# A change to a kernel

A Trainium2 kernel in Tile for eight cores. Each change is traced through the code before it is run; then its result is given, and at the end why.

## The inputs

From the reference program:

~~~python
D_MODEL = 1024
BATCH = 1
SEQ = 256
DEPTH = 1
CHUNK = 64
MEM_LEN = 256
POOL_GROUPS = 4
POOL_WIDTH = 512
POOL_GROUP_DIM = POOL_WIDTH // POOL_GROUPS
POOL_WINDOWS = (2, 4, 8, 16)
CONV_WIDTH = 512
DW_WIDTH = 31
ATTN_HEADS = 4
ATTN_HEAD_DIM = 128
ATTN_WIDTH = ATTN_HEADS * ATTN_HEAD_DIM
N_BRANCH = 3
COL_POOL = POOL_WIDTH
COL_CONV = COL_POOL + 2 * CONV_WIDTH
COL_Q = COL_CONV + ATTN_WIDTH
IN_COLS = COL_Q + N_BRANCH * D_MODEL
N_EXPERTS = 32
TOP_K = 4
D_FF = D_MODEL
SWIGLU_LIMIT = 7.0
SWIGLU_ALPHA = 1.702
MOE_BLOCK = 256
LN_EPS = 1e-5
DEEPNORM_ALPHA = (2.0 * DEPTH) ** 0.25
DEEPNORM_BETA = (8.0 * DEPTH) ** -0.25
kernel_name = "hybrid_pool_conv_memattn_moe_deepnorm"
_first_inputs = setup_float32
_narrow_inputs = setup_float32
~~~

## The kernel

This version passes the check below. Parts that the changes do not touch are left out, as marked.

~~~python
import concourse.bass as bass
from concourse import mybir
from concourse.masks import make_identity
E8 = ("core_a", "core_b", "hbm")
BF = mybir.dt.bfloat16
F32 = mybir.dt.float32
F16 = mybir.dt.float16
ALU = mybir.AluOpType
ACT = mybir.ActivationFunctionType
AX = mybir.AxisListType
G = [list(range(8))]
ALPHA = 2.0 ** 0.25
EPS = 1e-5
CAP = 128
def input_shard_spec():
    return {
        "pool_proj": (None, None, E8),
        "conv_dw": (None, None, E8),
        "conv_dw_b": (None, E8),
        "conv_pw": (None, None, E8),
        "conv_pw_b": (None, E8),
        "attn_o": (None, None, E8),
# ... lines 23 to 28 left out
def kernel(tc, ins, outs):
    nc = tc.nc
    out = outs[0]
    V, S, P, T, SP = nc.vector, nc.scalar, nc.gpsimd, nc.tensor, nc.sync
    I = {k: v[0] if len(v.shape) > 1 and v.shape[0] == 1 else v for k, v in ins.items()}
    pid_sp = SP.partition_id()
    pid_act = S.partition_id()
    pid_dve = V.partition_id()
    from contextlib import ExitStack
    with ExitStack() as es:
        cst = es.enter_context(tc.sbuf_pool(name="cst", bufs=1))
        wpool_ = es.enter_context(tc.sbuf_pool(name="wst", bufs=19))
        psum = es.enter_context(tc.psum_pool(name="psum", bufs=8))
        def ps(shape, dt=F32, name="ps"):
            return psum.tile(shape, dt, tag="ps", name=name)
        evP = cst.tile([64, 8, 256], BF, name="evP")
        evC = cst.tile([128, 8, 128], F32, name="evC")
        evO = cst.tile([128, 8, 128], F16, name="evO")
        r2 = cst.tile([128, 2, 1024], BF, name="r2")
        X = cst.tile([128, 2, 1024], F16, name="X")
        GA = cst.tile([128, 2, 32], F32, name="GA")
        yr = [cst.tile([128, 2, 256], BF, name=f"yr{q}") for q in range(4)]
        fin = cst.tile([128, 2, 1024], BF, name="fin")
        cc = es.enter_context(
            tc.collective(
                replica_groups=G,
                shared_outs=[evP[:], evC[:], evO[:], r2[:], X[:], GA[:], fin[:]] + [t[:] for t in yr],
                sems=11,
            )
        )
        identf = cst.tile([128, 128], F32, name="identf")
        make_identity(nc, identf[:])
        ident = cst.tile([128, 128], BF, name="ident")
        V.tensor_copy(ident[:], identf[:])
        ident16 = cst.tile([128, 128], F16, name="ident16")
        V.tensor_copy(ident16[:], identf[:])
        ones_bf = cst.tile([128, 128], BF, name="ones_bf")
        V.memset(ones_bf[:], 1.0)
        nhalf = cst.tile([128, 4], F32, name="nhalf")
        V.memset(nhalf[:], -0.5)
        id64 = cst.tile([128, 64], F32, name="id64")
        V.tensor_reduce(out=id64[:], in_=identf[:].rearrange("p (a c) -> p c a", c=64), axis=AX.X, op=ALU.add)
        zsel = cst.tile([128, 240], BF, name="zsel")
        t32 = cst.tile([128, 32], F32, name="t32")
        blk = cst.tile([128, 4, 32], F32, name="blk")
        bones = cst.tile([128, 128], BF, name="bones")
        qsel = cst.tile([4, 4, 32], BF, name="qsel")
        utri = cst.tile([128, 128], BF, name="utri")
        iota_r = cst.tile([128, 128], F32, name="iota_r")
        def late_constants():
            V.memset(zsel[:], 0.0)
            with nc.allow_low_precision("0/1 values"):
                V.tensor_reduce(out=zsel[:, 112:128], in_=identf[:].rearrange("p (r i) -> p i r", i=16), axis=AX.X, op=ALU.add)
            V.tensor_reduce(out=t32[:], in_=identf[:].rearrange("p (q t) -> p t q", t=32), axis=AX.X, op=ALU.add)
            V.tensor_scalar(out=blk[:], in0=t32[:].unsqueeze(1).broadcast_to([128, 4, 32]), scalar1=1.0 / 1024, scalar2=None, op0=ALU.mult)
            V.memset(bones[:], 0.0)
            V.memset(bones[0:64, 0:64], 1.0 / 512)
            V.memset(bones[64:128, 64:128], 1.0 / 512)
            V.tensor_copy(qsel[:], identf[0:4, 0:4].unsqueeze(2).broadcast_to([4, 4, 32]))
            P.memset(utri[:], 1.0)
            P.affine_select(out=utri[:], in_=utri[:], pattern=[[1, 128]], compare_op=ALU.is_gt, fill=0.0, base=0, channel_multiplier=-1)
            P.iota(iota_r[:], pattern=[[1, 128]], base=0, channel_multiplier=0, allow_small_or_imprecise_dtypes=True)
        def sel_qh(q, h):
            off = 32 * q + 16 * h
            return zsel[:, 112 - off : 240 - off]
        VT = cst.tile([128, 128], F32, name="VT")
        VB = cst.tile([128, 41], F32, name="VB")
        vs = cst.tile([128, 8], F32, name="vs")
        vecs = cst.tile([128, 5, 256], F32, name="vecs")
        rbias = cst.tile([32, 32], F32, name="rbias")
        rw = cst.tile([128, 8, 32], F32, name="rw")
        bdn = cst.tile([4, 1024], BF, name="bdn")
        xr2 = cst.tile([128, 256], F32, name="xr2")
        def ln_quadrant(pool, z, s12, g_i, tag):
            pst = ps([128, 2])
            T.matmul(pst[:], lhsT=blk[:].rearrange("p a b -> p (a b)"), rhs=s12[:], start=True, stop=True)
            mv = pool.tile([128, 4], F32, name="mv" + tag)
            V.tensor_copy(mv[:, 0:2], pst[:])
            V.tensor_tensor(out=mv[:, 2:3], in0=mv[:, 0:1], in1=mv[:, 0:1], op=ALU.mult)
            V.scalar_tensor_tensor(out=mv[:, 2:3], in0=mv[:, 1:2], scalar=EPS, in1=mv[:, 2:3], op0=ALU.add, op1=ALU.subtract)
            P.tensor_tensor(out=mv[:, 3:4], in0=mv[:, 2:3], in1=nhalf[:, 0:1], op=ALU.pow)
            xn = pool.tile([128, 256], F32, name="xn" + tag)
            V.tensor_scalar(out=xn[:], in0=z[:], scalar1=mv[:, 0:1], scalar2=mv[:, 3:4], op0=ALU.subtract, op1=ALU.mult)
            V.tensor_tensor(out=xn[:], in0=xn[:], in1=vecs[:, g_i, :], op=ALU.mult)
            return xn
        with tc.sbuf_pool(name="p1", bufs=1) as p1:
            w_in = I["w_in"]
            xs = p1.tile([128, 2, 1024], BF, name="xs")
            for tt in range(2):
                SP.dma_start(out=xs[:, tt, :], in_=I["x"][128 * tt : 128 * (tt + 1), :])
            def row(ap, n):
                return ap.rearrange("(r f) -> r f", f=n)
            b_in = I["b_in"]
            vb = p1.tile([41, 64], BF, name="vb")
            S.dma_start(out=vb[0:24, :], in_=row(b_in[0:1536], 64))
            S.dma_start(out=vb[24:32, :], in_=row(I["conv_ln_g"], 64))
            S.dma_start(out=vb[32:40, :], in_=row(I["conv_ln_b"], 64))
            S.dma_start(out=vb[40:41, :], in_=row(I["conv_dw_b"], 64))
            cdw = p1.tile([31, 64], BF, name="cdw")
            S.dma_start(out=cdw[:], in_=I["conv_dw"])
            va = p1.tile([128, 128], BF, name="va")
            P.memset(va[:], 0.0)
            S.dma_start(out=va[0:40, :], in_=row(b_in, 128))
            S.dma_start(out=va[40:41, :], in_=row(I["conv_pw_b"], 128))
            S.dma_start(out=va[41:45, :], in_=row(I["pool_scale"], 128))
            S.dma_start(out=va[45:53, :], in_=row(ins["mem_ln_g"][:], 128))
            S.dma_start(out=va[53:61, :], in_=row(ins["mem_ln_b"][:], 128))
            S.dma_start(out=va[64:128, :], in_=I["exp_up_b"].rearrange("e (m f) -> (e m) f", f=128))
            def wcols(off, n, name):
                t = p1.tile([128, 8, n], BF, name=name)
                SP.dma_start(out=t[:], in_=w_in[:, bass.ds(off, n)].rearrange("(k p) f -> p k f", p=128))
                return t
            wcg = wcols(pid_sp * 64 + 1024, 64, "wcg")
            wca = wcols(pid_sp * 64 + 512, 64, "wca")
            mems = p1.tile([128, 2, 1024], BF, tag="t1", name="mems")
            for tt in range(2):
                SP.dma_start(out=mems[:, tt, :], in_=I["mem"][128 * tt : 128 * (tt + 1), :])
            wpool = wcols(pid_sp * 64, 64, "wpool")
            wk = p1.tile([128, 8, 128], BF, name="wk")
            SP.dma_start(out=wk[:], in_=I["w_kv"][:, bass.ds((pid_sp // 2) * 128, 128)].rearrange("(k p) f -> p k f", p=128))
            wq = wcols((pid_sp // 2) * 128 + 1536, 128, "wq")
            wv = p1.tile([128, 8, 128], BF, name="wv")
            SP.dma_start(out=wv[:], in_=I["w_kv"][:, bass.ds((pid_sp // 2) * 128 + 512, 128)].rearrange("(k p) f -> p k f", p=128))
            wg = [wcols(pid_sp * 128 + 2048 + 1024 * b, 128, f"wg{b}") for b in range(3)]
            poolw = p1.tile([128, 4, 128], BF, name="poolw")
            SP.dma_start(out=poolw[:], in_=I["pool_w"].rearrange("g c d -> c g d"))
            proj = p1.tile([128, 4, 128], BF, name="proj")
            SP.dma_start(out=proj[:], in_=I["pool_proj"].rearrange("(g d) f -> d g f", d=128))
            cpw = p1.tile([128, 8, 128], BF, name="cpw")
            for d in range(2):
                SP.dma_start(out=cpw[64 * d : 64 * d + 64], in_=I["conv_pw"].rearrange("(r c) f -> c r f", c=64))
            ao = p1.tile([128, 4, 128], BF, name="ao")
            SP.dma_start(out=ao[:], in_=I["attn_o"].rearrange("(h d) f -> d h f", d=128))
            wo = p1.tile([128, 1024], BF, name="wo")
            SP.dma_start(out=wo[:], in_=I["w_out"])
            rwb = p1.tile([128, 8, 32], BF, name="rwb")
            P.dma_start(out=rwb[:], in_=I["router_w"].rearrange("(k p) e -> p k e", p=128))
            rows5 = p1.tile([4, 5, 256], BF, name="rows5")
            for i, nme in enumerate(["b_out", "ln1_g", "ln1_b", "ln2_g", "ln2_b"]):
                P.dma_start(out=rows5[:, i, :], in_=row(I[nme], 256))
            rbr = p1.tile([1, 32], BF, name="rbr")
            P.dma_start(out=rbr[:], in_=row(I["router_b"], 32))
            P.dma_start(out=bdn[:], in_=I["exp_down_b"])
            stream = []
            def sdma(o, i):
                d = SP.dma_start(out=o, in_=i)
                if len(stream) >= 5:
                    tc.add_manual_dep(
                        d.ins, stream[-5].ins.name,
                        mybir.DependencyInfo(mybir.DependencyClass.Sync, mybir.DependencyReason.DATA),
                        reason="pace the weight stream",
                    )
                stream.append(d)
            wup = []
            for e in range(4):
                wup.append([])
                for k in range(8):
                    t = wpool_.tile([128, 2048], BF, tag="w", name="wup")
                    for c in range(2):
                        sdma(t[:, 1024 * c : 1024 * c + 1024], I["exp_up"][e, 128 * k : 128 * (k + 1), 1024 * c : 1024 * c + 1024])
                    wup[e].append(t)
            wdn = {}
            for q in range(4):
                for e in range(4):
                    t = wpool_.tile([128, 8, 256], BF, tag="w", name="wdn")
# ... lines 194 to 196 left out
            wz = p1.tile([128, 512], BF, tag="csq", name="wz")
            V.memset(wz[:], 0.0)
            pwz = ps([128, 512])
            for i in range(14):
                T.matmul(pwz[:], lhsT=wz[:, 0:128], rhs=wz[:], start=True, stop=True)
            vb2 = p1.tile([41, 2, 64], BF, name="vb2")
            V.tensor_copy(vb2[:], vb[:].unsqueeze(1).broadcast_to([41, 2, 64]))
            cdw2 = p1.tile([31, 2, 64], BF, name="cdw2")
            V.tensor_copy(cdw2[:], cdw[:].unsqueeze(1).broadcast_to([31, 2, 64]))
            pv = ps([128, 80], BF)
            T.transpose(pv[:, 0:41], vb2[:].rearrange("r a f -> r (a f)"), ident[0:41, 0:41])
            T.transpose(pv[:, 48:79], cdw2[:].rearrange("r a f -> r (a f)"), ident[0:31, 0:31])
            V.tensor_copy(VB[:], pv[:, 0:41])
            V.tensor_copy(vs[:, 4:6].unsqueeze(2), VB[:, 8:24].rearrange("p (b r) -> p b r", r=8)[:, :, bass.ds(pid_dve, 1)])
            V.tensor_scalar(out=vs[:, 6:7], in0=vs[:, 5:6], scalar1=0.5, scalar2=None, op0=ALU.mult)
            hlb = p1.tile([128, 2, 8], F32, name="hlb")
            V.tensor_scalar(out=hlb[:].rearrange("p a r -> p (a r)"), in0=VB[:, 24:40], scalar1=0.5, scalar2=None, op0=ALU.mult)
            wcol = p1.tile([128, 16], F32, name="wcol")
            V.memset(wcol[:], 0.0)
            V.tensor_scalar(out=wcol[0:64, :], in0=pv[0:64, 48:79:2], scalar1=0.5, scalar2=None, op0=ALU.mult)
            V.tensor_scalar(out=wcol[64:128, 0:15], in0=pv[64:128, 49:79:2], scalar1=0.5, scalar2=None, op0=ALU.mult)
            dg = p1.tile([128, 16, 2, 64], BF, name="dg")
            for d, eng in ((0, V), (1, P)):
                eng.tensor_tensor(
                    out=dg[:, :, d, :],
                    in0=id64[:].unsqueeze(1).broadcast_to([128, 16, 64]),
                    in1=wcol[:].unsqueeze(2).broadcast_to([128, 16, 64]),
                    op=ALU.mult,
                )
            idx = p1.tile([128, 2, 256], F32, name="idx")
            P.iota(idx[:], pattern=[[-128, 2], [1, 256]], base=0, channel_multiplier=-1, allow_small_or_imprecise_dtypes=True)
            cnt = p1.tile([128, 256], F32, name="cnt")
            P.iota(cnt[:], pattern=[[1, 256]], base=1, channel_multiplier=0, allow_small_or_imprecise_dtypes=True)
            xT = p1.tile([128, 8, 256], BF, name="xT")
            def transpose_in(src, dst, evac, dt, idn):
                for kk in range(4):
                    pt = ps([128, 2, 2, 128], dt, name="pt")
                    for a in range(2):
                        for tt in range(2):
                            T.transpose(pt[:, a, tt, :], src[:, tt, 128 * (2 * kk + a) : 128 * (2 * kk + a) + 128], idn[:])
                    evac(kk, pt)
            def evac_x(kk, pt):
                o = xT[:, 2 * kk : 2 * kk + 2, :]
                i = pt[:].rearrange("p a t f -> p a (t f)")
                if kk % 2 == 0:
                    V.tensor_copy(o, i)
                else:
                    S.copy(o, i)
            transpose_in(xs, xT, evac_x, BF, ident)
            wca2 = p1.tile([128, 8, 2, 64], BF, tag="t4", name="wca2")
            wcg2 = p1.tile([128, 8, 2, 64], BF, tag="t5", name="wcg2")
            V.tensor_copy(wcg2[:], wcg[:].unsqueeze(2).broadcast_to([128, 8, 2, 64]))
            S.copy(wca2[:], wca[:].unsqueeze(2).broadcast_to([128, 8, 2, 64]))
            pa, pg = ps([128, 256]), ps([128, 256])
            for k in range(8):
                T.matmul(pg[:], lhsT=wcg2[:, k].rearrange("p a c -> p (a c)"), rhs=xT[:, k, :], start=k == 0, stop=k == 7)
            for k in range(8):
                T.matmul(pa[:], lhsT=wca2[:, k].rearrange("p a c -> p (a c)"), rhs=xT[:, k, :], start=k == 0, stop=k == 7)
            tg = p1.tile([128, 256], F32, name="tg")
            S.activation(tg[:], pg[:], ACT.Tanh, bias=vs[:, 6:7], scale=0.5)
            av = p1.tile([128, 256], F32, name="av")
            V.tensor_scalar(out=av[:], in0=pa[:], scalar1=vs[:, 4:5], scalar2=None, op0=ALU.add)
            hst = p1.tile([128, 288], BF, name="hst")
            V.memset(hst[:], 0.0)
# ... lines 261 to 265 left out
            mineC = p1.tile([128, 128], F32, name="mineC")
            V.tensor_scalar(out=mineC[0:64], in0=pcv[0:64, 0:128], scalar1=VB[0:64, 40:41], scalar2=None, op0=ALU.add)
            V.tensor_scalar(out=mineC[64:128], in0=pcv[64:128, 128:256], scalar1=VB[64:128, 40:41], scalar2=None, op0=ALU.add)
            cc.remote_dma_broadcast_einops(evC[:], mineC[:], remote_sem=cc.sems[0], repeat="R p f -> S p R f")
            cc.wait_inc(cc.sems[0], 16, acquire=[evC[:]])
            pva = ps([128, 128], BF)
            T.transpose(pva[:], va[:], ident[:])
# ... lines 273 to 275 left out
            hb = p1.tile([128, 3], F32, name="hb")
            V.tensor_scalar(out=hb[:], in0=vs[:, 1:4], scalar1=0.5, scalar2=None, op0=ALU.mult)
            mst = p1.tile([128, 2, 2, 6], F32, name="mst")
            mmv = p1.tile([128, 2, 2], F32, name="mmv")
# ... lines 280 to 283 left out
            mrs = p1.tile([128, 2], F32, name="mrs")
            V.tensor_scalar(out=mrs[:], in0=mmv[:, :, 1], scalar1=EPS, scalar2=None, op0=ALU.add)
            P.tensor_tensor(out=mrs[:], in0=mrs[:], in1=nhalf[:, 0:2], op=ALU.pow)
            mn = p1.tile([128, 2, 1024], F16, tag="t2", name="mn")
            for tt in range(2):
                V.tensor_scalar(out=mn[:, tt, :], in0=mems[:, tt, :], scalar1=mmv[:, tt, 0:1], scalar2=mrs[:, tt : tt + 1], op0=ALU.subtract, op1=ALU.mult)
            mT = p1.tile([128, 8, 256], F16, tag="t3", name="mT")
            def evac_m(kk, pt):
                for a in range(2):
                    k = 2 * kk + a
                    i = pt[:, a].rearrange("p t f -> p (t f)")
                    if a == 0:
                        V.tensor_scalar(out=mT[:, k, :], in0=i, scalar1=VT[:, 45 + k : 46 + k], scalar2=VT[:, 53 + k : 54 + k], op0=ALU.mult, op1=ALU.add)
                    else:
                        S.activation(mT[:, k, :], i, ACT.Identity, bias=VT[:, 53 + k : 54 + k], scale=VT[:, 45 + k : 46 + k])
            transpose_in(mn, mT, evac_m, F16, ident16)
            wtab = p1.tile([128, 4], F32, name="wtab")
            for g in range(4):
                V.memset(wtab[:, g : g + 1], float(2 ** (g + 1)))
            win = p1.tile([128, 1], F32, name="win")
            V.tensor_copy(win[:], wtab[:, bass.ds(pid_dve // 2, 1)])
            V.tensor_scalar(out=cnt[:], in0=cnt[:], scalar1=win[:, 0:1], scalar2=None, op0=ALU.min)
            inv = p1.tile([128, 256], F32, name="inv")
            V.reciprocal(inv[:], cnt[:])
            bandf = p1.tile([128, 2, 256], F32, tag="t6", name="bandf")
            V.tensor_scalar(out=bandf[:], in0=idx[:], scalar1=win[:, 0:1], scalar2=None, op0=ALU.is_lt)
            V.scalar_tensor_tensor(out=bandf[:], in0=idx[:], scalar=0.0, in1=bandf[:], op0=ALU.is_ge, op1=ALU.mult)
            V.scalar_tensor_tensor(out=idx[:], in0=idx[:], scalar=0.0, in1=cnt[:].unsqueeze(1).broadcast_to([128, 2, 256]), op0=ALU.is_equal, op1=ALU.mult)
            nband = p1.tile([128, 2, 256], BF, name="nband")
            V.tensor_tensor(out=nband[:], in0=bandf[:], in1=idx[:], op=ALU.subtract)
            rsel = p1.tile([24, 128], BF, name="rsel")
            V.tensor_copy(rsel[:], ident[0:24, bass.ds(pid_dve, 1)].broadcast_to([24, 128]))
            pu = ps([128, 2, 64])
            for tt in range(2):
                for k in range(8):
                    T.matmul(pu[:, tt, :], lhsT=xT[:, k, 128 * tt : 128 * tt + 128], rhs=wpool[:, k, :], start=k == 0, stop=False)
                T.matmul(pu[:, tt, :], lhsT=rsel[:], rhs=vb[0:24, :], start=False, stop=True)
            uh = p1.tile([128, 2, 2, 64], BF, name="uh")
            S.copy(uh[:, 0], pu[:])
            V.tensor_tensor(out=uh[:, 1], in0=pu[:], in1=uh[:, 0], op=ALU.subtract)
            pp = ps([64, 256])
            for a in range(2):
                for st in range(2):
                    T.matmul(pp[:], lhsT=uh[:, a, st, :], rhs=nband[:, st, :], start=(a, st) == (0, 0), stop=(a, st) == (1, 1))
            mineP = p1.tile([64, 256], BF, name="mineP")
            V.tensor_tensor(out=mineP[:], in0=pp[:], in1=inv[0:64, :], op=ALU.mult)
            cc.remote_dma_broadcast_einops(evP[:], mineP[:], remote_sem=cc.sems[1], repeat="R p f -> S p R f")
            cc.wait_inc(cc.sems[1], 16, acquire=[evP[:]])
            pk = ps([128, 256])
            for k in range(8):
                T.matmul(pk[:], lhsT=wk[:, k, :], rhs=mT[:, k, :], start=k == 0, stop=k == 7)
            kT = p1.tile([128, 256], F32, name="kT")
            S.copy(kT[:], pk[:])
            pvv = ps([128, 2, 128])
            for mt in range(2):
                for k in range(8):
                    T.matmul(pvv[:, mt, :], lhsT=mT[:, k, 128 * mt : 128 * mt + 128], rhs=wv[:, k, :], start=k == 0, stop=k == 7)
            vv = p1.tile([128, 2, 128], F16, name="vv")
# ... lines 342 to 345 left out
            qT = p1.tile([128, 128], F32, name="qT")
# ... lines 347 to 349 left out
            sm = p1.tile([128, 4], F32, name="sm")
            V.tensor_reduce(out=sm[:, 0:1], in_=psc[:], axis=AX.X, op=ALU.max)
            V.tensor_scalar(out=sm[:, 1:2], in0=sm[:, 0:1], scalar1=-(128.0 ** -0.5), scalar2=None, op0=ALU.mult)
            pe = p1.tile([128, 256], F32, name="pe")
            S.activation(pe[:], psc[:], ACT.Exp, bias=sm[:, 1:2], scale=128.0 ** -0.5, accum_out=sm[:, 2:3])
            V.reciprocal(sm[:, 3:4], sm[:, 2:3])
            pb = p1.tile([128, 256], F16, name="pb")
# ... lines 357 to 360 left out
            pT = p1.tile([128, 2, 128], F16, name="pT")
# ... lines 362 to 365 left out
            mineO = p1.tile([128, 128], F16, name="mineO")
# ... lines 367 to 370 left out
            gt = p1.tile([128, 3, 256], F32, name="gt")
            for b in range(3):
                pgt = ps([128, 256])
                for k in range(8):
                    T.matmul(pgt[:], lhsT=wg[b][:, k, :], rhs=xT[:, k, :], start=k == 0, stop=k == 7)
                S.activation(gt[:, b, :], pgt[:], ACT.Tanh, bias=hb[:, b : b + 1], scale=0.5)
            pwt = ps([128, 4, 128], BF)
            for g in range(4):
                T.transpose(pwt[:, g, :], poolw[:, g, :], ident[:])
            wT = p1.tile([128, 4, 128], F16, name="wT")
            for g in range(4):
                V.tensor_scalar(out=wT[:, g, :], in0=pwt[:, g, :], scalar1=VT[:, 41 + g : 42 + g], scalar2=None, op0=ALU.mult)
            pf = p1.tile([64, 8, 128], F16, name="pf")
            for a in range(2):
                ppf = ps([64, 4, 128])
                for r in range(4):
                    R = 4 * a + r
# ... lines 388 to 398 left out
            zx = p1.tile([128, 240], BF, name="zx")
# ... lines 400 to 402 left out
            for q in range(4):
                for h in range(2):
                    off = 32 * q + 16 * h
                    T.matmul(pxo[:], lhsT=zx[:, 112 - off : 240 - off], rhs=xs[:, h, 256 * q : 256 * q + 256], start=(q, h) == (0, 0), stop=(q, h) == (3, 1))
            xr = p1.tile([128, 256], F32, name="xr")
            V.scalar_tensor_tensor(out=xr[:], in0=pxo[:], scalar=ALPHA, in1=vecs[:, 0, :], op0=ALU.mult, op1=ALU.add)
            ebf = p1.tile([128, 8, 128], BF, tag="t4", name="ebf")
            V.tensor_copy(ebf[:, 0:4], evC[:, 0:4])
            S.copy(ebf[:, 4:8], evC[:, 4:8])
            pmn = ps([128, 128])
            for r in range(8):
                T.matmul(pmn[:], lhsT=bones[:], rhs=ebf[:, r, :], start=r == 0, stop=r == 7)
            cd = p1.tile([128, 8, 128], F32, tag="t2", name="cd")
            csq = p1.tile([128, 8, 128], BF, tag="csq", name="csq")
            for a in range(2):
                s_ = slice(4 * a, 4 * a + 4)
                V.tensor_tensor(out=cd[:, s_], in0=evC[:, s_], in1=pmn[:].unsqueeze(1).broadcast_to([128, 4, 128]), op=ALU.subtract)
                S.activation(csq[:, s_], cd[:, s_], ACT.Square)
            pvr = ps([128, 2])
            for r in range(8):
                T.matmul(pvr[:], lhsT=csq[:, r, :], rhs=bones[:, 0:128:64], start=r == 0, stop=r == 7)
            crs = p1.tile([128, 2], F32, name="crs")
            V.tensor_scalar(out=crs[:], in0=pvr[:], scalar1=EPS, scalar2=None, op0=ALU.add)
            P.tensor_tensor(out=crs[:], in0=crs[:], in1=nhalf[:, 0:2], op=ALU.pow)
            crb = p1.tile([128, 2, 64], F32, name="crb")
            V.tensor_copy(crb[:], crs[:].unsqueeze(2).broadcast_to([128, 2, 64]))
            prs = ps([128, 128])
            T.matmul(prs[:], lhsT=crb[:].rearrange("p a c -> p (a c)"), rhs=identf[:], start=True, stop=True)
            cg = p1.tile([128, 8, 128], F32, tag="t3", name="cg")
            ct = p1.tile([128, 8, 128], F32, tag="t1", name="ct")
            cs = p1.tile([128, 8, 128], F16, tag="t5", name="cs")
            for a in range(2):
                s_ = slice(4 * a, 4 * a + 4)
                V.tensor_tensor(out=cd[:, s_], in0=cd[:, s_], in1=prs[:].unsqueeze(1).broadcast_to([128, 4, 128]), op=ALU.mult)
                for r in range(4 * a, 4 * a + 4):
                    S.activation(ct[:, r, :], cd[:, r, :], ACT.Tanh, bias=hlb[:, 1, r : r + 1], scale=hlb[:, 0, r : r + 1])
                    V.tensor_scalar(out=cg[:, r, :], in0=cd[:, r, :], scalar1=VB[:, 24 + r : 25 + r], scalar2=VB[:, 32 + r : 33 + r], op0=ALU.mult, op1=ALU.add)
                V.scalar_tensor_tensor(out=cs[:, s_], in0=ct[:, s_], scalar=1.0, in1=cg[:, s_], op0=ALU.add, op1=ALU.mult)
# ... lines 441 to 443 left out
            for h in range(4):
                T.matmul(pya[:], lhsT=ao[:, h, :], rhs=evO[:, 2 * h : 2 * h + 2, :].rearrange("p a f -> p (a f)"), start=h == 0, stop=h == 3)
            yc = p1.tile([128, 256], F32, name="yc")
            for hf in range(2):
# ... lines 448 to 451 left out
            m0 = p1.tile([128, 256], F32, name="m0")
            V.scalar_tensor_tensor(out=m0[:], in0=gt[:, 0, :], scalar=1.0, in1=pyp[:], op0=ALU.add, op1=ALU.mult)
            m2 = p1.tile([128, 256], F32, name="m2")
            V.scalar_tensor_tensor(out=m2[:], in0=gt[:, 2, :], scalar=1.0, in1=pya[:], op0=ALU.add, op1=ALU.mult)
            V.tensor_tensor(out=m0[:], in0=m0[:], in1=m2[:], op=ALU.add)
            m1 = p1.tile([128, 256], F32, name="m1")
            V.scalar_tensor_tensor(out=m1[:], in0=gt[:, 1, :], scalar=1.0, in1=yc[:], op0=ALU.add, op1=ALU.mult)
            mg = p1.tile([128, 256], BF, name="mg")
            V.tensor_tensor(out=mg[:], in0=m0[:], in1=m1[:], op=ALU.add)
            part = p1.tile([128, 2, 1024], BF, tag="xs", name="part")
# ... lines 462 to 478 left out
            z1 = p1.tile([128, 256], F32, name="z1")
            s12 = p1.tile([128, 2], F32, name="s12")
            V.scalar_tensor_tensor(out=z1[:], in0=pz[:], scalar=1.0, in1=xr[:], op0=ALU.mult, op1=ALU.add, accum_out=s12[:, 0:1])
            zsq = p1.tile([128, 256], F32, name="zsq")
            S.activation(zsq[:], z1[:], ACT.Square, accum_out=s12[:, 1:2])
            xn = ln_quadrant(p1, z1, s12, 1, "1")
            x1 = p1.tile([128, 256], F32, name="x1")
            V.tensor_tensor(out=x1[:], in0=xn[:], in1=vecs[:, 2, :], op=ALU.add)
            x1b = p1.tile([128, 256], F16, name="x1b")
# ... lines 488 to 498 left out
            x1T = p1.tile([128, 2, 128], F32, name="x1T")
# ... lines 500 to 504 left out
            lg = p1.tile([32, 32], F32, name="lg")
            V.tensor_tensor(out=lg[:], in0=pl[:], in1=rbias[:], op=ALU.add)
            m8 = p1.tile([32, 8], F32, name="m8")
            V.max(out=m8[:], in_=lg[:])
            nm = p1.tile([32, 4], F32, name="nm")
            V.tensor_scalar(out=nm[:, 0:1], in0=m8[:, 0:1], scalar1=-1.0, scalar2=None, op0=ALU.mult)
            ex = p1.tile([32, 32], F32, name="ex")
            S.activation(ex[:], lg[:], ACT.Exp, bias=nm[:, 0:1])
            ge = p1.tile([32, 32], F32, name="ge")
# ... lines 514 to 518 left out
        with tc.sbuf_pool(name="p2", bufs=1) as p2, tc.sbuf_pool(name="p2b", bufs=2) as p2b:
            gl = p2.tile([128, 2, 4], F32, name="gl")
            V.tensor_copy(gl[:], GA[:, :, bass.ds(pid_dve * 4, 4)])
            hg = p2.tile([128, 2, 4], F32, name="hg")
            V.tensor_scalar(out=hg[:], in0=gl[:], scalar1=0.5, scalar2=None, op0=ALU.mult)
            glb = p2.tile([128, 2, 4], BF, name="glb")
            V.tensor_copy(glb[:], gl[:])
            mk = p2.tile([128, 2, 4], BF, name="mk")
# ... lines 527 to 531 left out
            pos = p2.tile([128, 2, 4], F32, name="pos")
            V.scalar_tensor_tensor(out=pos[:], in0=ppos[:], scalar=1.0, in1=mk[:], op0=ALU.add, op1=ALU.mult)
            V.tensor_scalar(out=pos[:], in0=pos[:], scalar1=-1.0, scalar2=None, op0=ALU.add)
            sel = p2.tile([128, 2, 4, CAP], F16, name="sel")
            sg = p2.tile([128, 2, 4, CAP], BF, name="sg")
# ... lines 537 to 539 left out
            sgT = p2.tile([128, 4, 256], BF, name="sgT")
# ... lines 541 to 543 left out
            glT = p2.tile([4, 2, 128], BF, name="glT")
            V.tensor_copy(glT[:], pgl[:])
            acts = []
            for e in range(4):
                XeT = p2b.tile([128, 8, CAP], F16, name="XeT")
# ... lines 549 to 558 left out
                g_ = p2b.tile([128, 8, CAP], F32, name="g_")
                l_ = p2b.tile([128, 8, CAP], F16, name="l_")
# ... lines 561 to 573 left out
                th = p2b.tile([128, 8, CAP], F16, name="th")
# ... lines 575 to 577 left out
                ac = p2.tile([128, 8, CAP], F16, name=f"ac{e}")
# ... lines 579 to 586 left out
            for q in range(4):
                ysb = []
                for e in range(4):
# ... lines 590 to 592 left out
                    yb = p2b.tile([128, 256], BF, name=f"yb{e}")
# ... lines 594 to 600 left out
                ysend = p2b.tile([128, 2, 256], BF, name="ysend")
# ... lines 602 to 609 left out
            z2 = p2.tile([128, 256], F32, name="z2")
            s12b = p2.tile([128, 2], F32, name="s12b")
            V.scalar_tensor_tensor(out=z2[:], in0=pz2[:], scalar=1.0, in1=xr2[:], op0=ALU.mult, op1=ALU.add, accum_out=s12b[:, 0:1])
            zs2 = p2.tile([128, 256], F32, name="zs2")
            S.activation(zs2[:], z2[:], ACT.Square, accum_out=s12b[:, 1:2])
            xn2 = ln_quadrant(p2, z2, s12b, 3, "2")
            ob = p2.tile([128, 256], BF, name="ob")
# ... lines 617 to 625 left out
~~~

## The check

Each version is built for the chip and then run in the instruction-level simulator with its race detector on. The run must end, and the outputs must be finite and agree with the reference within bounds. A version can fail by a data race, a semaphore race, a deadlock, NaN or inf, wrong values, a read of memory that it has not written, or a refusal by the build. The simulator fills memory that was never written with NaN and refuses most reads of bytes that still belong to an earlier tile. Tile gives a tile its slot at its first write; tiles of one tag take their slots in the order in which the code first writes them, while other ready work may be reordered; a deadlock over slots is found when the kernel is built.

## Change 1, to the kernel above

~~~diff
--- before.py
+++ after.py
@@ -56,12 +56,12 @@
                 sems=11,
             )
         )
+        ident = cst.tile([128, 128], BF, name="ident")
+        make_identity(nc, ident[:])
         identf = cst.tile([128, 128], F32, name="identf")
         make_identity(nc, identf[:])
-        ident = cst.tile([128, 128], BF, name="ident")
-        V.tensor_copy(ident[:], identf[:])
         ident16 = cst.tile([128, 128], F16, name="ident16")
-        V.tensor_copy(ident16[:], identf[:])
+        make_identity(nc, ident16[:])
         ones_bf = cst.tile([128, 128], BF, name="ones_bf")
         V.memset(ones_bf[:], 1.0)
         nhalf = cst.tile([128, 4], F32, name="nhalf")
@@ -114,6 +114,20 @@
         with tc.sbuf_pool(name="p1", bufs=1) as p1:
             w_in = I["w_in"]
             xs = p1.tile([128, 2, 1024], BF, name="xs")
+            issued = []
+            def paced(o, i, cost):
+                d = SP.dma_start(out=o, in_=i)
+                ahead = 0.0
+                for prev, c in reversed(issued):
+                    if ahead >= 2.9:
+                        tc.add_manual_dep(
+                            d.ins, prev.ins.name,
+                            mybir.DependencyInfo(mybir.DependencyClass.Sync, mybir.DependencyReason.DATA),
+                            reason="keep the DMA queue short",
+                        )
+                        break
+                    ahead += c
+                issued.append((d, cost))
             for tt in range(2):
                 SP.dma_start(out=xs[:, tt, :], in_=I["x"][128 * tt : 128 * (tt + 1), :])
             def row(ap, n):
@@ -126,41 +140,43 @@
             S.dma_start(out=vb[40:41, :], in_=row(I["conv_dw_b"], 64))
             cdw = p1.tile([31, 64], BF, name="cdw")
             S.dma_start(out=cdw[:], in_=I["conv_dw"])
+            warm = p1.tile([128, 4], F32, name="warm")
+            S.activation(warm[:], nhalf[:], ACT.Tanh)
             va = p1.tile([128, 128], BF, name="va")
-            P.memset(va[:], 0.0)
-            S.dma_start(out=va[0:40, :], in_=row(b_in, 128))
-            S.dma_start(out=va[40:41, :], in_=row(I["conv_pw_b"], 128))
-            S.dma_start(out=va[41:45, :], in_=row(I["pool_scale"], 128))
-            S.dma_start(out=va[45:53, :], in_=row(ins["mem_ln_g"][:], 128))
-            S.dma_start(out=va[53:61, :], in_=row(ins["mem_ln_b"][:], 128))
-            S.dma_start(out=va[64:128, :], in_=I["exp_up_b"].rearrange("e (m f) -> (e m) f", f=128))
+            V.memset(va[:], 0.0)
+            P.dma_start(out=va[0:40, :], in_=row(b_in, 128))
+            P.dma_start(out=va[40:41, :], in_=row(I["conv_pw_b"], 128))
+            P.dma_start(out=va[41:45, :], in_=row(I["pool_scale"], 128))
+            P.dma_start(out=va[45:53, :], in_=row(ins["mem_ln_g"][:], 128))
+            P.dma_start(out=va[53:61, :], in_=row(ins["mem_ln_b"][:], 128))
+            P.dma_start(out=va[64:128, :], in_=I["exp_up_b"].rearrange("e (m f) -> (e m) f", f=128))
             def wcols(off, n, name):
                 t = p1.tile([128, 8, n], BF, name=name)
-                SP.dma_start(out=t[:], in_=w_in[:, bass.ds(off, n)].rearrange("(k p) f -> p k f", p=128))
+                paced(t[:], w_in[:, bass.ds(off, n)].rearrange("(k p) f -> p k f", p=128), n / 88)
                 return t
             wcg = wcols(pid_sp * 64 + 1024, 64, "wcg")
             wca = wcols(pid_sp * 64 + 512, 64, "wca")
             mems = p1.tile([128, 2, 1024], BF, tag="t1", name="mems")
             for tt in range(2):
-                SP.dma_start(out=mems[:, tt, :], in_=I["mem"][128 * tt : 128 * (tt + 1), :])
+                paced(mems[:, tt, :], I["mem"][128 * tt : 128 * (tt + 1), :], 0.8)
+            wk = p1.tile([128, 8, 128], BF, name="wk")
+            paced(wk[:], I["w_kv"][:, bass.ds((pid_sp // 2) * 128, 128)].rearrange("(k p) f -> p k f", p=128), 1.45)
             wpool = wcols(pid_sp * 64, 64, "wpool")
-            wk = p1.tile([128, 8, 128], BF, name="wk")
-            SP.dma_start(out=wk[:], in_=I["w_kv"][:, bass.ds((pid_sp // 2) * 128, 128)].rearrange("(k p) f -> p k f", p=128))
             wq = wcols((pid_sp // 2) * 128 + 1536, 128, "wq")
             wv = p1.tile([128, 8, 128], BF, name="wv")
-            SP.dma_start(out=wv[:], in_=I["w_kv"][:, bass.ds((pid_sp // 2) * 128 + 512, 128)].rearrange("(k p) f -> p k f", p=128))
+            paced(wv[:], I["w_kv"][:, bass.ds((pid_sp // 2) * 128 + 512, 128)].rearrange("(k p) f -> p k f", p=128), 1.45)
+            poolw = p1.tile([128, 4, 128], BF, name="poolw")
+            paced(poolw[:], I["pool_w"].rearrange("g c d -> c g d"), 0.73)
+            proj = p1.tile([128, 4, 128], BF, name="proj")
+            paced(proj[:], I["pool_proj"].rearrange("(g d) f -> d g f", d=128), 0.73)
             wg = [wcols(pid_sp * 128 + 2048 + 1024 * b, 128, f"wg{b}") for b in range(3)]
-            poolw = p1.tile([128, 4, 128], BF, name="poolw")
-            SP.dma_start(out=poolw[:], in_=I["pool_w"].rearrange("g c d -> c g d"))
-            proj = p1.tile([128, 4, 128], BF, name="proj")
-            SP.dma_start(out=proj[:], in_=I["pool_proj"].rearrange("(g d) f -> d g f", d=128))
             cpw = p1.tile([128, 8, 128], BF, name="cpw")
             for d in range(2):
-                SP.dma_start(out=cpw[64 * d : 64 * d + 64], in_=I["conv_pw"].rearrange("(r c) f -> c r f", c=64))
+                paced(cpw[64 * d : 64 * d + 64], I["conv_pw"].rearrange("(r c) f -> c r f", c=64), 0.73)
             ao = p1.tile([128, 4, 128], BF, name="ao")
-            SP.dma_start(out=ao[:], in_=I["attn_o"].rearrange("(h d) f -> d h f", d=128))
+            paced(ao[:], I["attn_o"].rearrange("(h d) f -> d h f", d=128), 0.73)
             wo = p1.tile([128, 1024], BF, name="wo")
-            SP.dma_start(out=wo[:], in_=I["w_out"])
+            paced(wo[:], I["w_out"], 0.8)
             rwb = p1.tile([128, 8, 32], BF, name="rwb")
             P.dma_start(out=rwb[:], in_=I["router_w"].rearrange("(k p) e -> p k e", p=128))
             rows5 = p1.tile([4, 5, 256], BF, name="rows5")
@@ -169,16 +185,8 @@
             rbr = p1.tile([1, 32], BF, name="rbr")
             P.dma_start(out=rbr[:], in_=row(I["router_b"], 32))
             P.dma_start(out=bdn[:], in_=I["exp_down_b"])
-            stream = []
             def sdma(o, i):
-                d = SP.dma_start(out=o, in_=i)
-                if len(stream) >= 5:
-                    tc.add_manual_dep(
-                        d.ins, stream[-5].ins.name,
-                        mybir.DependencyInfo(mybir.DependencyClass.Sync, mybir.DependencyReason.DATA),
-                        reason="pace the weight stream",
-                    )
-                stream.append(d)
+                paced(o, i, 0.79)
             wup = []
             for e in range(4):
                 wup.append([])
@@ -197,7 +205,7 @@
             wz = p1.tile([128, 512], BF, tag="csq", name="wz")
             V.memset(wz[:], 0.0)
             pwz = ps([128, 512])
-            for i in range(14):
+            for i in range(8):
                 T.matmul(pwz[:], lhsT=wz[:, 0:128], rhs=wz[:], start=True, stop=True)
             vb2 = p1.tile([41, 2, 64], BF, name="vb2")
             V.tensor_copy(vb2[:], vb[:].unsqueeze(1).broadcast_to([41, 2, 64]))
@@ -216,17 +224,37 @@
             V.tensor_scalar(out=wcol[0:64, :], in0=pv[0:64, 48:79:2], scalar1=0.5, scalar2=None, op0=ALU.mult)
             V.tensor_scalar(out=wcol[64:128, 0:15], in0=pv[64:128, 49:79:2], scalar1=0.5, scalar2=None, op0=ALU.mult)
             dg = p1.tile([128, 16, 2, 64], BF, name="dg")
-            for d, eng in ((0, V), (1, P)):
-                eng.tensor_tensor(
-                    out=dg[:, :, d, :],
-                    in0=id64[:].unsqueeze(1).broadcast_to([128, 16, 64]),
-                    in1=wcol[:].unsqueeze(2).broadcast_to([128, 16, 64]),
-                    op=ALU.mult,
-                )
-            idx = p1.tile([128, 2, 256], F32, name="idx")
-            P.iota(idx[:], pattern=[[-128, 2], [1, 256]], base=0, channel_multiplier=-1, allow_small_or_imprecise_dtypes=True)
+            V.tensor_tensor(
+                out=dg[:],
+                in0=id64[:].unsqueeze(1).unsqueeze(2).broadcast_to([128, 16, 2, 64]),
+                in1=wcol[:].unsqueeze(2).unsqueeze(3).broadcast_to([128, 16, 2, 64]),
+                op=ALU.mult,
+            )
+            wtab = p1.tile([128, 4], F32, name="wtab")
+            for g in range(4):
+                V.memset(wtab[:, g : g + 1], float(2 ** (g + 1)))
+            win = p1.tile([128, 1], F32, name="win")
+            V.tensor_copy(win[:], wtab[:, bass.ds(pid_dve // 2, 1)])
+            idx = p1.tile([128, 256], F32, name="idx")
+            P.iota(idx[:], pattern=[[1, 256]], base=0, channel_multiplier=-1, allow_small_or_imprecise_dtypes=True)
             cnt = p1.tile([128, 256], F32, name="cnt")
             P.iota(cnt[:], pattern=[[1, 256]], base=1, channel_multiplier=0, allow_small_or_imprecise_dtypes=True)
+            cntp = p1.tile([128, 1], F32, name="cntp")
+            P.iota(cntp[:], pattern=[[0, 1]], base=1, channel_multiplier=1, allow_small_or_imprecise_dtypes=True)
+            V.tensor_scalar(out=cnt[:], in0=cnt[:], scalar1=win[:, 0:1], scalar2=None, op0=ALU.min)
+            V.tensor_scalar(out=cntp[:], in0=cntp[:], scalar1=win[:, 0:1], scalar2=None, op0=ALU.min)
+            bandf = p1.tile([128, 256], F32, name="bandf")
+            V.tensor_scalar(out=bandf[:], in0=idx[:], scalar1=win[:, 0:1], scalar2=None, op0=ALU.is_lt)
+            band0 = p1.tile([128, 256], BF, name="band0")
+            V.scalar_tensor_tensor(out=band0[:], in0=idx[:], scalar=0.0, in1=bandf[:], op0=ALU.is_ge, op1=ALU.mult)
+            dcnt = p1.tile([128, 2, 128], BF, name="dcnt")
+            V.tensor_scalar(out=dcnt[:, 0, :], in0=ident[:], scalar1=cntp[:, 0:1], scalar2=None, op0=ALU.mult)
+            V.tensor_scalar(out=dcnt[:, 1, :], in0=ident[:], scalar1=win[:, 0:1], scalar2=None, op0=ALU.mult)
+            band1 = p1.tile([128, 128], BF, name="band1")
+            V.tensor_tensor(out=band1[:], in0=band0[:, 0:128], in1=dcnt[:, 1, :], op=ALU.subtract)
+            V.tensor_tensor(out=band0[:, 0:128], in0=band0[:, 0:128], in1=dcnt[:, 0, :], op=ALU.subtract)
+            rsel = p1.tile([24, 128], BF, name="rsel")
+            V.tensor_copy(rsel[:], ident[0:24, bass.ds(pid_dve, 1)].broadcast_to([24, 128]))
             xT = p1.tile([128, 8, 256], BF, name="xT")
             def transpose_in(src, dst, evac, dt, idn):
                 for kk in range(4):
@@ -243,15 +271,11 @@
                 else:
                     S.copy(o, i)
             transpose_in(xs, xT, evac_x, BF, ident)
-            wca2 = p1.tile([128, 8, 2, 64], BF, tag="t4", name="wca2")
-            wcg2 = p1.tile([128, 8, 2, 64], BF, tag="t5", name="wcg2")
-            V.tensor_copy(wcg2[:], wcg[:].unsqueeze(2).broadcast_to([128, 8, 2, 64]))
-            S.copy(wca2[:], wca[:].unsqueeze(2).broadcast_to([128, 8, 2, 64]))
             pa, pg = ps([128, 256]), ps([128, 256])
             for k in range(8):
-                T.matmul(pg[:], lhsT=wcg2[:, k].rearrange("p a c -> p (a c)"), rhs=xT[:, k, :], start=k == 0, stop=k == 7)
+                T.matmul(pg[:], lhsT=wcg[:, k].unsqueeze(1).broadcast_to([128, 2, 64]), rhs=xT[:, k, :], start=k == 0, stop=k == 7)
             for k in range(8):
-                T.matmul(pa[:], lhsT=wca2[:, k].rearrange("p a c -> p (a c)"), rhs=xT[:, k, :], start=k == 0, stop=k == 7)
+                T.matmul(pa[:], lhsT=wca[:, k].unsqueeze(1).broadcast_to([128, 2, 64]), rhs=xT[:, k, :], start=k == 0, stop=k == 7)
             tg = p1.tile([128, 256], F32, name="tg")
             S.activation(tg[:], pg[:], ACT.Tanh, bias=vs[:, 6:7], scale=0.5)
             av = p1.tile([128, 256], F32, name="av")
@@ -297,22 +321,6 @@
                     else:
                         S.activation(mT[:, k, :], i, ACT.Identity, bias=VT[:, 53 + k : 54 + k], scale=VT[:, 45 + k : 46 + k])
             transpose_in(mn, mT, evac_m, F16, ident16)
-            wtab = p1.tile([128, 4], F32, name="wtab")
-            for g in range(4):
-                V.memset(wtab[:, g : g + 1], float(2 ** (g + 1)))
-            win = p1.tile([128, 1], F32, name="win")
-            V.tensor_copy(win[:], wtab[:, bass.ds(pid_dve // 2, 1)])
-            V.tensor_scalar(out=cnt[:], in0=cnt[:], scalar1=win[:, 0:1], scalar2=None, op0=ALU.min)
-            inv = p1.tile([128, 256], F32, name="inv")
-            V.reciprocal(inv[:], cnt[:])
-            bandf = p1.tile([128, 2, 256], F32, tag="t6", name="bandf")
-            V.tensor_scalar(out=bandf[:], in0=idx[:], scalar1=win[:, 0:1], scalar2=None, op0=ALU.is_lt)
-            V.scalar_tensor_tensor(out=bandf[:], in0=idx[:], scalar=0.0, in1=bandf[:], op0=ALU.is_ge, op1=ALU.mult)
-            V.scalar_tensor_tensor(out=idx[:], in0=idx[:], scalar=0.0, in1=cnt[:].unsqueeze(1).broadcast_to([128, 2, 256]), op0=ALU.is_equal, op1=ALU.mult)
-            nband = p1.tile([128, 2, 256], BF, name="nband")
-            V.tensor_tensor(out=nband[:], in0=bandf[:], in1=idx[:], op=ALU.subtract)
-            rsel = p1.tile([24, 128], BF, name="rsel")
-            V.tensor_copy(rsel[:], ident[0:24, bass.ds(pid_dve, 1)].broadcast_to([24, 128]))
             pu = ps([128, 2, 64])
             for tt in range(2):
                 for k in range(8):
@@ -323,10 +331,10 @@
             V.tensor_tensor(out=uh[:, 1], in0=pu[:], in1=uh[:, 0], op=ALU.subtract)
             pp = ps([64, 256])
             for a in range(2):
-                for st in range(2):
-                    T.matmul(pp[:], lhsT=uh[:, a, st, :], rhs=nband[:, st, :], start=(a, st) == (0, 0), stop=(a, st) == (1, 1))
+                T.matmul(pp[:], lhsT=uh[:, a, 0, :], rhs=band0[:], start=a == 0, stop=False)
+                T.matmul(pp[:, 128:256], lhsT=uh[:, a, 1, :], rhs=band1[:], start=False, stop=a == 1)
             mineP = p1.tile([64, 256], BF, name="mineP")
-            V.tensor_tensor(out=mineP[:], in0=pp[:], in1=inv[0:64, :], op=ALU.mult)
+            V.tensor_tensor(out=mineP[:], in0=pp[:], in1=cnt[0:64, :], op=ALU.divide)
             cc.remote_dma_broadcast_einops(evP[:], mineP[:], remote_sem=cc.sems[1], repeat="R p f -> S p R f")
             cc.wait_inc(cc.sems[1], 16, acquire=[evP[:]])
             pk = ps([128, 256])
@@ -368,6 +376,38 @@
             cc.remote_dma_broadcast_einops(evO[:], mineO[:], remote_sem=cc.sems[2], repeat="R p f -> S p R f")
             cc.wait_inc(cc.sems[2], 16, acquire=[evO[:]])
             late_constants()
+            ebf = p1.tile([128, 8, 128], BF, tag="t4", name="ebf")
+            V.tensor_copy(ebf[:, 0:4], evC[:, 0:4])
+            S.copy(ebf[:, 4:8], evC[:, 4:8])
+            pmn = ps([128, 128])
+            for r in range(8):
+                T.matmul(pmn[:], lhsT=bones[:], rhs=ebf[:, r, :], start=r == 0, stop=r == 7)
+            cd = p1.tile([128, 8, 128], F32, tag="t2", name="cd")
+            csq = p1.tile([128, 8, 128], BF, tag="csq", name="csq")
+            for a in range(2):
+                s_ = slice(4 * a, 4 * a + 4)
+                V.tensor_tensor(out=cd[:, s_], in0=evC[:, s_], in1=pmn[:].unsqueeze(1).broadcast_to([128, 4, 128]), op=ALU.subtract)
+                S.activation(csq[:, s_], cd[:, s_], ACT.Square)
+            pvr = ps([128, 2])
+            for r in range(8):
+                T.matmul(pvr[:], lhsT=csq[:, r, :], rhs=bones[:, 0:128:64], start=r == 0, stop=r == 7)
+            crs = p1.tile([128, 2], F32, name="crs")
+            V.tensor_scalar(out=crs[:], in0=pvr[:], scalar1=EPS, scalar2=None, op0=ALU.add)
+            P.tensor_tensor(out=crs[:], in0=crs[:], in1=nhalf[:, 0:2], op=ALU.pow)
+            crb = p1.tile([128, 2, 64], F32, name="crb")
+            V.tensor_copy(crb[:], crs[:].unsqueeze(2).broadcast_to([128, 2, 64]))
+            prs = ps([128, 128])
+            T.matmul(prs[:], lhsT=crb[:].rearrange("p a c -> p (a c)"), rhs=identf[:], start=True, stop=True)
+            cg = p1.tile([128, 8, 128], F32, tag="t3", name="cg")
+            ct = p1.tile([128, 8, 128], F32, tag="t1", name="ct")
+            cs = p1.tile([128, 8, 128], F16, tag="t5", name="cs")
+            for a in range(2):
+                s_ = slice(4 * a, 4 * a + 4)
+                V.tensor_tensor(out=cd[:, s_], in0=cd[:, s_], in1=prs[:].unsqueeze(1).broadcast_to([128, 4, 128]), op=ALU.mult)
+                for r in range(4 * a, 4 * a + 4):
+                    S.activation(ct[:, r, :], cd[:, r, :], ACT.Tanh, bias=hlb[:, 1, r : r + 1], scale=hlb[:, 0, r : r + 1])
+                    V.tensor_scalar(out=cg[:, r, :], in0=cd[:, r, :], scalar1=VB[:, 24 + r : 25 + r], scalar2=VB[:, 32 + r : 33 + r], op0=ALU.mult, op1=ALU.add)
+                V.scalar_tensor_tensor(out=cs[:, s_], in0=ct[:, s_], scalar=1.0, in1=cg[:, s_], op0=ALU.add, op1=ALU.mult)
             gt = p1.tile([128, 3, 256], F32, name="gt")
             for b in range(3):
                 pgt = ps([128, 256])
@@ -406,38 +446,6 @@
                     T.matmul(pxo[:], lhsT=zx[:, 112 - off : 240 - off], rhs=xs[:, h, 256 * q : 256 * q + 256], start=(q, h) == (0, 0), stop=(q, h) == (3, 1))
             xr = p1.tile([128, 256], F32, name="xr")
             V.scalar_tensor_tensor(out=xr[:], in0=pxo[:], scalar=ALPHA, in1=vecs[:, 0, :], op0=ALU.mult, op1=ALU.add)
-            ebf = p1.tile([128, 8, 128], BF, tag="t4", name="ebf")
-            V.tensor_copy(ebf[:, 0:4], evC[:, 0:4])
-            S.copy(ebf[:, 4:8], evC[:, 4:8])
-            pmn = ps([128, 128])
-            for r in range(8):
-                T.matmul(pmn[:], lhsT=bones[:], rhs=ebf[:, r, :], start=r == 0, stop=r == 7)
-            cd = p1.tile([128, 8, 128], F32, tag="t2", name="cd")
-            csq = p1.tile([128, 8, 128], BF, tag="csq", name="csq")
-            for a in range(2):
-                s_ = slice(4 * a, 4 * a + 4)
-                V.tensor_tensor(out=cd[:, s_], in0=evC[:, s_], in1=pmn[:].unsqueeze(1).broadcast_to([128, 4, 128]), op=ALU.subtract)
-                S.activation(csq[:, s_], cd[:, s_], ACT.Square)
-            pvr = ps([128, 2])
-            for r in range(8):
-                T.matmul(pvr[:], lhsT=csq[:, r, :], rhs=bones[:, 0:128:64], start=r == 0, stop=r == 7)
-            crs = p1.tile([128, 2], F32, name="crs")
-            V.tensor_scalar(out=crs[:], in0=pvr[:], scalar1=EPS, scalar2=None, op0=ALU.add)
-            P.tensor_tensor(out=crs[:], in0=crs[:], in1=nhalf[:, 0:2], op=ALU.pow)
-            crb = p1.tile([128, 2, 64], F32, name="crb")
-            V.tensor_copy(crb[:], crs[:].unsqueeze(2).broadcast_to([128, 2, 64]))
-            prs = ps([128, 128])
-            T.matmul(prs[:], lhsT=crb[:].rearrange("p a c -> p (a c)"), rhs=identf[:], start=True, stop=True)
-            cg = p1.tile([128, 8, 128], F32, tag="t3", name="cg")
-            ct = p1.tile([128, 8, 128], F32, tag="t1", name="ct")
-            cs = p1.tile([128, 8, 128], F16, tag="t5", name="cs")
-            for a in range(2):
-                s_ = slice(4 * a, 4 * a + 4)
-                V.tensor_tensor(out=cd[:, s_], in0=cd[:, s_], in1=prs[:].unsqueeze(1).broadcast_to([128, 4, 128]), op=ALU.mult)
-                for r in range(4 * a, 4 * a + 4):
-                    S.activation(ct[:, r, :], cd[:, r, :], ACT.Tanh, bias=hlb[:, 1, r : r + 1], scale=hlb[:, 0, r : r + 1])
-                    V.tensor_scalar(out=cg[:, r, :], in0=cd[:, r, :], scalar1=VB[:, 24 + r : 25 + r], scalar2=VB[:, 32 + r : 33 + r], op0=ALU.mult, op1=ALU.add)
-                V.scalar_tensor_tensor(out=cs[:, s_], in0=ct[:, s_], scalar=1.0, in1=cg[:, s_], op0=ALU.add, op1=ALU.mult)
             pyp, pya = ps([128, 256]), ps([128, 256])
             for R in range(8):
                 T.matmul(pyp[:], lhsT=pf[:, R, :], rhs=evP[:, R, :], start=R == 0, stop=R == 7)
~~~

### Trace

1. The hunks in order.
 - Identities: `ident` and `ident16` are built by `make_identity` directly instead of copied from `identf`.
 - `paced` with the list `issued` is added; it adds manual Sync dependencies between SP DMAs.
 - `warm` [128,4] gets a Tanh of `nhalf`. `va` is cleared on Vector and filled by Pool DMAs.
 - SP loads go through `paced`; `wk`, `poolw` and `proj` move; `stream` goes; the `wz` loop runs 8 times instead of 14.
 - `dg` is one Vector instruction. The band tables move up: `idx` and `bandf` shrink, and `cntp`, `band0`, `dcnt`, `band1` are new.
 - `wca2`/`wcg2` (tags t4, t5) go; `lhsT` is a broadcast of `wcg`/`wca`.
 - `inv`, `nband` and tag t6 go; `pp` is accumulated by four matmuls of two widths, then divided by `cnt`.
 - The convolution norm block (t4, t2, csq, t3, t1, t5; PSUM `pmn`, `pvr`, `prs`) moves to just after `late_constants()`.

2. Identities. `ident` is read by `T.transpose(pv[:, 0:41], ..., ident[0:41, 0:41])`, and `identf` by `id64`; both writes precede these in the code. The body of `make_identity` is not printed; 0 and 1 are exact in BF and F16. The kernel's own `utri` is a BF tile made by Pool memset and `affine_select`, so that kind of narrow write already has a working form here.

3. `paced`. Can a dependency point forward or at itself? `issued` is walked before `(d, cost)` is appended, so every edge points backwards. First trip, `wcg`: list empty, no edge. `wca`: 0.73 ahead after one entry, no edge. `mems` tt=0: 0+0.727+0.727=1.45, no edge. tt=1: 2.25. `wk`: ahead is 0.8+0.8+0.73+0.73=3.05, but the test comes before each addition and the list ends, so no edge. `wpool`: 1.45, 2.25, 3.05, then `prev` is `wca`: edge. Steady weight stream: 0.79×4=3.16, so the edge goes to the fifth previous DMA, as `stream[-5]` did. A later weight DMA also waits for one of 19 slots, whose release depends on compute that needs earlier loads. The added edges name only earlier loads, and all small loads precede the stream. No cycle follows. `sdma` returned None before and still does; whether left-out lines 194 to 196 name `stream` cannot be seen.

4. `warm` reads `nhalf`, written by `V.memset(nhalf[:], -0.5)`. Nothing reads `warm`; `pwz` is likewise an unread result.

5. `va`. `V.memset(va[:], 0.0)` covers 128 rows; the DMAs then cover 0:61 and 64:128, leaving 61:64 zero. The overlapping write is a tracked dependency, so the DMAs wait. All are plain BF copies, which the GpSimd queue may issue. The transpose into `pva` reads afterwards.

6. `dg`. `id64` becomes [128,1,1,64] and `wcol` [128,16,1,1]; both broadcast to [128,16,2,64], the shape of `dg`. Is the rank too large? Beyond the partition there are three dims, within the three-dim patterns the Trainium skill (DVE scalar operands) gives for tensor_tensor. Both d halves get the same product as before. `wcol` is memset in full, then its halves are written. Legal.

7. Band tables. `win` comes from `wtab` at `pid_dve // 2`, now written before use: values 2, 4, 8, 16. `idx[p,t] = t-p`. `bandf = (t-p < win)`, `band0 = (t-p >= 0)*bandf`. The old table for st=0 subtracted `cnt[t]` where t=p, which is min(p+1, win); `cntp` starts at base 1 with multiplier 1, hence the same. For st=1 the diagonal is at t=128+p, where min(129+p, win)=win since win is at most 16; `dcnt[:, 1]` is `ident*win`. For st=1 and t<128, t-s is negative and the old table was zero, so dropping those columns loses nothing. At p=127, t=130, win=4: difference 3, so `band0` holds 1 in its right half; st=0 keeps its spill. Integers to 16 are exact in BF.

8. Could `band1` read `band0` after its diagonal was subtracted? `band1` is traced first from `band0[:, 0:128]`; the next line overwrites that range and must wait as a write after read. The final in-place subtract has an identical source and destination pattern on a two-source operation, so no half-shifted overlap arises.

9. Broadcast weights. `wcg[:, k]` is [128,64]; it becomes [128,2,64] with step 0 on the middle dim, 128 columns, and the output `pg` has 128 partitions. Column 64+c repeats c, exactly what `wcg2` stored. The operand still takes its partitions from dim 0, with later steps inside the row. Does the matmul builder take a three-dim stationary operand? Every other printed `lhsT` is two-dim, and the Trainium skill does not say that a repeated stationary column is refused; its fast-load limits concern speed and step range. This remains a real uncertainty, not a finding.

10. `pp` accumulation. Order: a=0 `pp[:]` start=True over 256 columns; then `pp[:, 128:256]` start=False; a=1 both start=False. The Trainium skill (PSUM) states that `first_mm` clears the bank's bits and sets those it writes, and that a later matmul adds where set. All 256 columns are set by the first matmul, so columns 128:256 take four products and 0:128 two. Columns 0:128 never receive `stop=True`. Does that matter? The same page says `last_mm` has no observable effect on hardware, and the division depends on every `pp` write. The operands match: `uh[:, a, 0]` with `band0`, `uh[:, a, 1]` with `band1`.

11. Division. `in0=pp` is the one PSUM tensor and `cnt[0:64]` lies in SBUF, so the single-PSUM-input rule holds. `cnt` is min(t+1, win), at least 1, so no inf. The old `idx` line that read `cnt` is gone. Vector has a divide ALU operation behind reciprocal; acceptance in `tensor_tensor` is not stated for certain.

12. Moved block. `evC` is acquired at `cc.wait_inc(cc.sems[0], 16, ...)`, far earlier. `bones` is written in `late_constants()` directly above; `hlb`, `VB`, `identf` are earlier. Tags: `cd` on t2 follows `mn`, read by `transpose_in(mn, ...)`; `cg` on t3 follows `mT`, last read by `pk` and `pvv`; `ct` on t1 follows `mems`, read for `mn`; `csq` follows `wz`. All printed earlier reads stand above the new position. t4 and t5 have no printed earlier tile. Each of `pmn`, `pvr`, `prs` is released by readers inside the block, so eight PSUM slots cannot lock on them. `cs` stays live until the later convolution product, with no printed t5 tile between.

13. Space falls: 5 KiB per partition of t6, `inv`, `nband` and half of `idx` leave, and about 2.3 KiB of tables enter. t4 and t5 keep 2048 bytes through `ebf` and `cs`.

14. Weighing: no value, ordering, slot or initialisation fault was found. What is left is builder acceptance of the broadcast `lhsT` and of divide. The riskiest new access is the partial-width accumulation `pp[:, 128:256]`; it is closed by `start=a == 0` on the full-width matmul before it. The forecast is a pass.

Verdict before the run: it passes the check (chance of passing: 77 in 100).

### Result

The version was refused by the build.

~~~text
AssertionError: matmul: the stationary operand (lhsT) lowers to [[512, 128], [0, 2], [1, 64]], which must be a [K, M] pattern with exactly one free dimension (got 3 dims including the partition dim); slice or rearrange lhsT so its free dims merge (the compiler back end: "RHS AP can only have one free dimension")
~~~

## Trying a fix

The builder refuses a stationary operand that lowers to `[[512, 128], [0, 2], [1, 64]]`. The 512 is one row of `wcg` or `wca` (8 x 64 elements), 128 the partitions, and the step 0 with count 2 comes from `.unsqueeze(1).broadcast_to([128, 2, 64])`. A step of 0 cannot merge with the 64 unit steps, so two free dims remain where exactly one is allowed. The change set this off in the `pg` loop, traced first, and in the `pa` loop, which has the same slip; step 9 left it as an uncertainty. A repair can supply 128 adjacent stationary columns holding each weight block twice. Materialising them once in `wcg2` and `wca2` does so for both loops; splitting each product into two 64-partition outputs would also do, but adds accumulation groups.

~~~diff
--- before.py
+++ after.py
@@ -272,9 +272,13 @@
                     S.copy(o, i)
             transpose_in(xs, xT, evac_x, BF, ident)
+            wca2 = p1.tile([128, 8, 2, 64], BF, tag="t4", name="wca2")
+            wcg2 = p1.tile([128, 8, 2, 64], BF, tag="t5", name="wcg2")
+            V.tensor_copy(wcg2[:], wcg[:].unsqueeze(2).broadcast_to([128, 8, 2, 64]))
+            S.copy(wca2[:], wca[:].unsqueeze(2).broadcast_to([128, 8, 2, 64]))
             pa, pg = ps([128, 256]), ps([128, 256])
             for k in range(8):
-                T.matmul(pg[:], lhsT=wcg[:, k].unsqueeze(1).broadcast_to([128, 2, 64]), rhs=xT[:, k, :], start=k == 0, stop=k == 7)
+                T.matmul(pg[:], lhsT=wcg2[:, k].rearrange("p a c -> p (a c)"), rhs=xT[:, k, :], start=k == 0, stop=k == 7)
             for k in range(8):
-                T.matmul(pa[:], lhsT=wca[:, k].unsqueeze(1).broadcast_to([128, 2, 64]), rhs=xT[:, k, :], start=k == 0, stop=k == 7)
+                T.matmul(pa[:], lhsT=wca2[:, k].rearrange("p a c -> p (a c)"), rhs=xT[:, k, :], start=k == 0, stop=k == 7)
             tg = p1.tile([128, 256], F32, name="tg")
             S.activation(tg[:], pg[:], ACT.Tanh, bias=vs[:, 6:7], scale=0.5)
~~~

Each `lhsT` now lowers to one unit-step free dim of 128, the form the passing kernel used. Tags t4 and t5 already hold 2048 bytes for `ebf` and `cs`, so space is unchanged, and both tiles are read before the moved block reuses their slots. The build stopped before the later lines, so it may have hidden a refusal of `ALU.divide` or trouble with the partial-width accumulation in `pp`. Those are the remaining doubts; a pass is likelier than not. Chance of passing: 80 in 100.

The patched version stopped with an error in the simulator.

~~~text
concourse.bass_interp.WorkerFailure: Worker process crashed during simulation: 1 (exit code 1), 2 (exit code 1), 3 (exit code 1), 4 (exit code 1), 5 (exit code 1), 6 (exit code 1), 7 (exit code 1), 8 (exit code 1)
Worker 1 raised NotImplementedError: DVE TensorTensor wait:S[PE_88]>=97 out=[dt.bfloat16@mineP_579_set:[[256, 64], [1, 256]]] in=[dt.float32@ps_574_set:[[256, 64], [1, 256]], dt.float32@cnt_407_set:[[256, 64], [1, 256]]] op=AluOpType.divide  update:S[DVE_88]++1 layer=timed_kernel: divide has no VectorE implementation on trn2 (neuron-cc rejects it); use GpSimd
(The other workers' errors are in this exception's `raised`, and on stderr.)
~~~

### A second try, on top of the first

The first fault is gone: the build accepted the doubled weights, and the simulator now shows a second fault which the first hid. All eight workers crashed; worker 1 names a DVE TensorTensor whose output is `mineP` [64, 256] in bf16, whose inputs are a float32 `ps` tile (`pp`) and `cnt`, and whose op is divide. The message says that divide has no VectorE implementation on trn2. The change's line `V.tensor_tensor(out=mineP[:], in0=pp[:], in1=cnt[0:64, :], op=ALU.divide)` caused it; step 11 left its acceptance open. GpSimd, which the message suggests, cannot read `pp` in PSUM. A repair can divide by `cnt` on Vector with supported operations: take `inv` as the reciprocal once `cnt` has its minimum, then multiply `pp` by it. No other printed line uses divide.

~~~diff
--- before.py
+++ after.py
@@ -243,4 +243,6 @@
             P.iota(cntp[:], pattern=[[0, 1]], base=1, channel_multiplier=1, allow_small_or_imprecise_dtypes=True)
             V.tensor_scalar(out=cnt[:], in0=cnt[:], scalar1=win[:, 0:1], scalar2=None, op0=ALU.min)
+            inv = p1.tile([128, 256], F32, name="inv")
+            V.reciprocal(inv[:], cnt[:])
             V.tensor_scalar(out=cntp[:], in0=cntp[:], scalar1=win[:, 0:1], scalar2=None, op0=ALU.min)
             bandf = p1.tile([128, 256], F32, name="bandf")
@@ -339,5 +341,5 @@
                 T.matmul(pp[:, 128:256], lhsT=uh[:, a, 1, :], rhs=band1[:], start=False, stop=a == 1)
             mineP = p1.tile([64, 256], BF, name="mineP")
-            V.tensor_tensor(out=mineP[:], in0=pp[:], in1=cnt[0:64, :], op=ALU.divide)
+            V.tensor_tensor(out=mineP[:], in0=pp[:], in1=inv[0:64, :], op=ALU.mult)
             cc.remote_dma_broadcast_einops(evP[:], mineP[:], remote_sem=cc.sems[1], repeat="R p f -> S p R f")
             cc.wait_inc(cc.sems[1], 16, acquire=[evP[:]])
~~~

Reciprocal and multiply are the operations and operand shapes of the passing kernel, and `cnt` is at least 1, so `inv` stays finite. `inv` adds 1 KiB per partition, less than the band tables gave up. The instruction that failed waits for PE work that includes `pp`, so its four matmuls raised no error of their own. The run has not yet reached the moved norm block or compared any output, so a fault there could still show. Chance of passing: 87 in 100.

The patched version passed the check.

The check passes, which confirms that both faults are gone; the patched version was not run on a chip. The patch cures them without adding order beyond data dependencies. It gives up two parts of the change, the broadcast operand without copies and the removal of `inv`; the other hunks stay, none proven alone. Writing `pg` and `pa` as two 64-partition halves was not tried.

## Why change 1 failed

The deciding rule comes from the first message: without `perf_mode=DoubleRow`, as here, a stationary operand is a `[K, M]` pattern with exactly one free dimension. Here the two free dims, of counts 2 and 64, become one only where the outer step equals the inner step times the inner count, 1 × 64. Before the change this held for `wcg2[:, k]` and `wca2[:, k]`, whose inner dims have steps 64 and 1, so `rearrange("p a c -> p (a c)")` gave one run of 128.

The second rule comes from the simulator's message: divide is not implemented on VectorE for trn2. Before the change `V.reciprocal(inv[:], cnt[:])` and a multiplication kept the kernel clear of it. Moving the division of `pp` to GpSimd as it stands is closed, since GpSimd cannot read PSUM.

On a chip. The build refuses this version, so no program exists and nothing reaches a chip.

The trace in hindsight. Step 9 reached the line and asked the right question, "Does the matmul builder take a three-dim stationary operand?", noted that "Every other printed `lhsT` is two-dim", and then left it as "not a finding". It checked shape, output partitions and dim 0, but never worked out whether steps 0 and 1 merge. The removed lines were a sign: two whole tiles and two copies existed only to make the repetition real, and the calls flattened them with `rearrange`. `blk` and `crb` are materialised and flattened in the same way before serving as `lhsT`.

Step 14 left two open legality questions and still forecast a pass; the runs answered both with a refusal. For the second, step 11 named the divide operation "behind reciprocal" and left acceptance open; a divide inside the reciprocal does not make `ALU.divide` available to a Vector `tensor_tensor`. Step 14 also called the partial-width accumulation `pp[:, 128:256]` the riskiest new access; it stands unchanged in the patched version, which passed.

The totals of step 13 hold for the change as written; the patched version takes back 1 KiB of the saving for `inv`.

To carry over. When it replaces an operation by another, establish that the engine implements the new one; a related operation on that engine is no proof.
